# A change to a kernel

A Trainium2 kernel in Tile. Each change is traced through the code before it is run; then its result is given, and at the end why.

## The inputs

From the reference program:

~~~python
D_MODEL = 1024
BATCH = 1
SEQ = 256
DEPTH = 1
HGRN_HEADS = 8
HGRN_DK = D_MODEL // HGRN_HEADS
HGRN_DV = D_MODEL // HGRN_HEADS
HGRN_CHUNK = 64
MOBA_HEADS = 8
MOBA_HD = D_MODEL // MOBA_HEADS
MOBA_BLOCK = 256
MOBA_TOPK = 3
MOBA_QCHUNK = 16
ROPE_THETA = 10000.0
D_FF = ((8 * D_MODEL + 3 * 256 - 1) // (3 * 256)) * 256
N_PROJ = 2 * HGRN_HEADS * HGRN_DK + 2 * HGRN_HEADS * HGRN_DV + 3 * MOBA_HEADS * MOBA_HD + 2 * D_MODEL
DN_ALPHA = (2.0 * DEPTH) ** 0.25
DN_BETA = (8.0 * DEPTH) ** -0.25
LN_EPS = 1e-5
RMS_EPS = 1e-6
kernel_name = 'hybrid_hgrn2_moba_deepnorm'
_drawn_inputs = setup_inputs
def setup_inputs(seed: int = 0) -> dict:
    key = jax.random.key(seed)
    ks = jax.random.split(key, 16)
    def nrm(k, shape, scale):
        return jax.random.normal(k, shape, jnp.float32) * scale
    d_a = HGRN_HEADS * HGRN_DV
    d_b = MOBA_HEADS * MOBA_HD
    return {
        'x': nrm(ks[0], (BATCH, SEQ, D_MODEL), 1.0),
        'w_in': nrm(ks[1], (DEPTH, D_MODEL, N_PROJ), D_MODEL ** -0.5),
        'lb_logits': nrm(ks[2], (DEPTH + 1, HGRN_HEADS * HGRN_DK), 0.1),
        'hgrn_norm_w': 1.0 + nrm(ks[3], (DEPTH, d_a), 0.02),
        'w_branch_a': nrm(ks[4], (DEPTH, d_a, D_MODEL), d_a ** -0.5),
        'w_branch_b': nrm(ks[5], (DEPTH, d_b, D_MODEL), d_b ** -0.5),
        'b_gate': nrm(ks[6], (DEPTH, 2 * D_MODEL), 0.1),
        'w_out': nrm(ks[7], (DEPTH, D_MODEL, D_MODEL), D_MODEL ** -0.5 * DN_BETA),
        'ln1_w': 1.0 + nrm(ks[8], (DEPTH, D_MODEL), 0.02),
        'ln1_b': nrm(ks[9], (DEPTH, D_MODEL), 0.02),
        'w_ffn_in': nrm(ks[10], (DEPTH, D_MODEL, 2 * D_FF), D_MODEL ** -0.5),
        'w_ffn_down': nrm(ks[11], (DEPTH, D_FF, D_MODEL), D_FF ** -0.5 * DN_BETA),
        'ln2_w': 1.0 + nrm(ks[12], (DEPTH, D_MODEL), 0.02),
        'ln2_b': nrm(ks[13], (DEPTH, D_MODEL), 0.02),
    }
def setup_inputs(seed=0):
    import zlib
    import numpy as np
    out = dict(_drawn_inputs(seed))
    spreads = {}
    factors = {'lb_logits': 8.0,
     'hgrn_norm_w': 24.97,
     'b_gate': 7.994,
     'ln1_w': 2.88,
     'ln1_b': 2.726,
     'ln2_w': 24.012,
     'ln2_b': 22.881,
     'w_branch_b': 3.19}
    for name, (base, spread) in spreads.items():
        noise = np.random.default_rng([zlib.crc32(name.encode()), seed]).standard_normal(out[name].shape)
        drawn = base * np.exp(spread * noise) if base else spread * noise
        out[name] = jnp.asarray(drawn.astype(out[name].dtype))
    for name, factor in factors.items():
        out[name] = (out[name] * factor).astype(out[name].dtype)
    return out
~~~

## The kernel

This version passes the check below. Parts that the changes do not touch are left out, as marked.

~~~python
import math
from contextlib import ExitStack
import numpy as np
import concourse.bass as bass
import concourse.tile as tile
from concourse import mybir
from concourse._compat import with_exitstack
F32 = mybir.dt.float32
F32R = mybir.dt.float32r
U32 = mybir.dt.uint32
AF = mybir.ActivationFunctionType
ALU = mybir.AluOpType
PSUM = bass.MemoryType.PSUM
P = 128
T = 256
NT = T // P
D = 1024
KC = D // P
H = 8
FF = 2816
NF = FF // P
LEVELS = 7
ALPHA = 2.0 ** 0.25
LN_EPS = 1e-5
RMS_EPS = 1e-6
SCALE = P ** -0.5
NEG = -1e30
LOOKAHEAD = 3
WARM = 7
EARLY = 4
HOLD_IN = 2
KQ = 8
KW = 16
PRODUCTS = (11, "u1", "u2", "u3", 22, "u4", 21)
SUMS = (("u1", 11), ("u3", 12), ("u1", 12, "add"), ("u3", 22, "add"),
        ("u2", "u1"), ("u2", 22, "add"), ("u4", "u2"), ("u4", 21, "add"))
C_COS = 0
C_SIN = C_COS + T
C_CAUSAL = C_SIN + T
C_MASK = C_CAUSAL + 3 * P
C_END = C_MASK + LEVELS * P
ORDER = np.concatenate([np.arange(P), np.arange(T - 1, P - 1, -1)])
def shape_constants():
    c = np.zeros((P, C_END), np.float32)
    i = np.arange(P)
    c[:, C_CAUSAL:C_CAUSAL + P] = np.where(i[None, :] <= i[:, None], 0.0, NEG)
    c[:, C_CAUSAL + 2 * P:C_MASK] = np.where(i[None, :] >= i[:, None], 0.0, NEG)
    half = P // 2
    inv = np.float32(10000.0) ** (-np.arange(half, dtype=np.float32) / np.float32(half))
    ang = np.arange(T, dtype=np.float32)[:, None] * inv.astype(np.float32)[None, :]
    cos = np.cos(ang.astype(np.float64)).astype(np.float32)[ORDER].T
    sin = np.sin(ang.astype(np.float64)).astype(np.float32)[ORDER].T
    c[:, C_COS:C_COS + T] = np.concatenate([cos, cos], 0)
    c[:, C_SIN:C_SIN + T] = np.concatenate([-sin, sin], 0)
    for l in range(LEVELS):
        n = 2 ** l
        b, r = i >> (l + 1), (i >> l) & 1
        m = (b[:, None, None, None] == np.arange(64 // n)[None, :, None, None]) & \
            (r[:, None, None, None] == np.arange(2)[None, None, :, None]) & np.ones((1, 1, 1, n), bool)
        c[:, C_MASK + l * P:C_MASK + (l + 1) * P] = m.reshape(P, P)
    return np.concatenate([np.eye(P, dtype=np.float32), c], 1)
def plan():
    blocks, steps = [], []
    def block(*key):
        if key not in blocks:
            blocks.append(key)
        return blocks.index(key)
    def add(w, k0, kn, c0, n, held=False):
        steps.append((block(w, k0, kn, c0 if isinstance(c0, tuple) else (c0,), n), kn, held))
    def quarter(k0, b):
        i, j = divmod(b, 10)
        return block("w_ffn_down", k0 + (i - 1) * KQ // 2, KQ // 2, ((j - 1) * 512,), 512)
    def feat(w, c0, n):
        for c in range(c0, c0 + n, 256):
            add(w, 0, 8, c, 256)
    def tok(w, c0, n):
        for c in range(c0, c0 + n, 512):
            add(w, 0, 4, c, 512)
            add(w, 4, 4, c, 512)
    tok("w_in", 1024, 512)
    feat("w_in", 1536, 512)
    feat("w_in", 0, 1024)
    tok("w_in", 2048, 1024)
    feat("w_in", 3072, 1024)
    feat("w_in", 8192, 1024)
    feat("w_in", 7168, 1024)
    for c in range(2):
        feat("w_in", 5120 + c * 512, 512)
        feat("w_in", 4096 + c * 512, 512)
        tok("w_in", 6144 + c * 512, 512)
    feat("w_branch_a", 0, 1024)
    feat("w_branch_b", 0, 1024)
    for k in range(0, KC, 2):
        add("w_out", k, 2, 0, 1024)
    for j in range(0, EARLY, 2):
        for k in range(0, KC, 4):
            add("w_ffn_in", k, 4, (j * P, FF + j * P), 256, j < HOLD_IN)
    for j in range(EARLY, NF, 2):
        add("w_ffn_in", 0, 8, j * P, 256)
        add("w_ffn_in", 0, 8, FF + j * P, 256)
    for b in PRODUCTS:
        for k in range(0, KW, KQ):
            steps.append(((k, b) if isinstance(b, str) else quarter(k, b), KQ // 2, False))
    for k in range(KW, NF, 2):
        add("w_ffn_down", k, 2, 0, 1024)
    sums = [((k, op[0]), (k, op[1]) if isinstance(op[1], str) else quarter(k, op[1]), len(op) == 3)
            for op in SUMS for k in range(0, KW, KQ)]
    return blocks, steps, sums
@with_exitstack
def hybrid_layer_kernel(ctx: ExitStack, tc, x, xT, vecs, wts, ln1_w, ln1_b, ln2_w, ln2_b, consts, out):
    nc = tc.nc
    pool = lambda name, bufs, **kw: ctx.enter_context(tc.tile_pool(name=name, bufs=bufs, **kw))
    cp = pool("cp", 1)
# ... lines 114 to 119 left out
    klp = scan.enter_context(tc.tile_pool(name="klp", bufs=1))
    hd2 = scan.enter_context(tc.tile_pool(name="hd2", bufs=2))
    mm = pool("mm", 4, space=PSUM)
    aux = pool("aux", 4, space=PSUM)
    def slot(name, dt=F32):
        return big.tile([P, 2048], dt, tag="s8", name=name)
    def r32(ap):
        return ap.bitcast(F32)
    class Pair:
        def __init__(self, name):
            self.parts = [slot(f"{name}{i}", F32R).rearrange("p (k u t) -> p k u t", k=KC // 2, u=2)
                          for i in range(2)]
        def __getitem__(self, key):
            u, ks, ts = key
            if isinstance(ks, int):
                i, ks = divmod(ks, KC // 2)
            else:
                i, k0 = divmod(ks.start, KC // 2)
                ks = slice(k0, k0 + ks.stop - ks.start)
            return self.parts[i][:, ks, u, ts]
        def both(self, k):
            i, k = divmod(k, KC // 2)
            return self.parts[i][:, k, :, :]
    _, loads, sums = plan()
    mixed_weights = {}
    def source(at):
        if not isinstance(at, tuple):
            return wts[at]
        if at not in mixed_weights:
            mixed_weights[at] = tc.dram_tile([P, 2048], F32, name=f"{at[1]}_{at[0]}")
        return mixed_weights[at]
    ready = []
    state = {"next": 0}
    def split(dst_h, dst_l, src):
        nc.scalar.copy(dst_h, src)
        nc.vector.tensor_sub(dst_l, src, r32(dst_h))
    def ks_of(pieces):
        at = np.cumsum((0,) + tuple(pieces))
        return [slice(int(a), int(b)) for a, b in zip(at[:-1], at[1:])]
    def stage(pieces=None, eng=nc.vector):
        i = state["next"]
        if i >= len(loads):
            return
        state["next"] += 1
        at, k, held = loads[i]
        src = source(at).rearrange("p (k c) -> p k c", k=k)
        view = lambda z: z.rearrange("p (k c) -> p k c", k=k)
        home, tag = (late, "late") if state.get("four") and i % 4 == 0 else (wraw, "raw")
        raw = view(home.tile([P, 2048], F32, tag=tag, name=f"raw{i}"))
        if held:
            h, l = view(slot(f"wh{i}", F32R)), view(slot(f"wl{i}", F32R))
        else:
            h = view(whi.tile([P, 2048], F32R, tag="h", name=f"wh{i}"))
            l = view(wlo.tile([P, 2048], F32R, tag="l", name=f"wl{i}"))
        for ks in ks_of(pieces or (k,)):
            nc.sync.dma_start(raw[:, ks, :], src[:, ks, :])
            nc.scalar.copy(h[:, ks, :], raw[:, ks, :])
            yield
            eng.tensor_sub(l[:, ks, :], raw[:, ks, :], r32(h[:, ks, :]))
            yield
        ready.append((h, l))
    mark = cp.tile([P, 1], F32, tag="mark", name="mark")
    def sum_weights(behind):
        dst, src, add = sums.pop(0)
        tc.keep_in_program_order(nc.gpsimd.tensor_tensor(mark, behind, behind, op=ALU.add))
        more = dict(accum_op=ALU.add, max_dma_last_dim=2048) if add else {}
        tc.keep_in_program_order(nc.gpsimd.dma_start(source(dst), source(src), **more))
    def fetch(ahead=LOOKAHEAD):
        while state["next"] < len(loads) and len(ready) < 1 + ahead:
            list(stage())
        return ready.pop(0)
    def prefetch(n):
        for _ in range(n):
            list(stage())
    xTr = slot("xTr").rearrange("p (k t) -> p k t", k=KC)
    xTh = slot("xTh", F32R).rearrange("p (k t) -> p k t", k=KC)
    xTl = slot("xTl", F32R).rearrange("p (k t) -> p k t", k=KC)
    vec = cp.tile([P, 5 * H], F32, tag="vec", name="vec")
    ident = cp.tile([P, P], F32, tag="ident", name="ident")
    cst = klp.tile([P, C_END], F32, tag="cst", name="cst")
# ... lines 200 to 203 left out
    ones = klp.tile([P, P], F32R, tag="ones", name="ones")
    half = cp.tile([P, 4], F32, tag="half", name="half")
    nw = vec[:, 16:24]
    bg = vec[:, 24:40]
    lb = cp.tile([P, 2 * H], F32, tag="lb", name="lb")
    def lower_bounds():
        lbm = cp.tile([P, 4 * H], F32, tag="lbm", name="lbm")
        nc.vector.tensor_max(lbm[:, 0:H], vec[:, 0:H], vec[:, H:2 * H])
        nc.vector.tensor_sub(lbm[:, H:2 * H], vec[:, 0:H], lbm[:, 0:H])
        nc.vector.tensor_sub(lbm[:, 2 * H:3 * H], vec[:, H:2 * H], lbm[:, 0:H])
        lbe = cp.tile([P, 4 * H], F32, tag="lbe", name="lbe")
        nc.scalar.activation(lbe[:, 0:2 * H], lbm[:, H:3 * H], AF.Exp)
        nc.vector.tensor_add(lbe[:, 2 * H:3 * H], lbe[:, 0:H], lbe[:, H:2 * H])
        nc.vector.reciprocal(lbe[:, 3 * H:4 * H], lbe[:, 2 * H:3 * H])
        nc.vector.tensor_mul(lb[:, 0:H], lbe[:, 0:H], lbe[:, 3 * H:4 * H])
        nc.vector.tensor_scalar(lb[:, H:2 * H], lb[:, 0:H], -1.0, 1.0, op0=ALU.mult, op1=ALU.add)
    def feat_pair(name, ah=None, al=None):
        ah, al = (xTh, xTl) if ah is None else (ah, al)
        wh, wl = fetch()
        ps = mm.tile([P, 2, T], F32, tag="mm", name=name)
        for f in range(2):
            feat_steps(ps[:, f, :], wh, wl, f, ah, al, range(KC))
        return ps
    def feat_steps(ps, wh, wl, f, ah, al, ks, k0=0):
        wcol = slice(f * P, (f + 1) * P)
        for k in ks:
            kk = k0 + k
            nc.tensor.matmul(ps, wh[:, k, wcol], ah[:, kk, :], start=(kk == 0), stop=False)
            nc.tensor.matmul(ps, wh[:, k, wcol], al[:, kk, :], start=False, stop=False)
            nc.tensor.matmul(ps, wl[:, k, wcol], ah[:, kk, :], start=False, stop=(kk == KC - 1))
    def feat_first(pss, tiles):
        for q, (wh, wl) in enumerate(tiles):
            for k in range(4):
                for f, ps in enumerate(pss):
                    feat_steps(ps, wh, wl, f, xTh, xTl, (k,), 4 * q)
    def tok_chunk(name, evac):
        pss = [mm.tile([P, 512], F32, tag="mm", name=f"{name}_{t}") for t in range(NT)]
        for q in range(2):
            wh, wl = fetch()
            for t in range(NT):
                ts = slice(t * P, (t + 1) * P)
                for k in range(4):
                    kk = 4 * q + k
                    nc.tensor.matmul(pss[t], xTh[:, kk, ts], wh[:, k, :], start=(kk == 0), stop=False)
                    nc.tensor.matmul(pss[t], xTl[:, kk, ts], wh[:, k, :], start=False, stop=False)
                    nc.tensor.matmul(pss[t], xTh[:, kk, ts], wl[:, k, :], start=False, stop=(kk == KC - 1))
            yield
        for t in range(NT):
            evac(t, pss[t])
    halves = lambda z: z.rearrange("p (u h t) -> p u h t", u=NT, h=H)
    Fg, Kt, Qg = halves(slot("Fg")), halves(slot("Kt")), halves(slot("Qg"))
    by_half = lambda ps: ps.rearrange("p (u t) -> p u t", u=NT)
    def forget(h, ps):
        nc.scalar.activation(Kt[:, :, h, :], by_half(ps), AF.Sigmoid, scale=-1.0)
        nc.scalar.activation(Fg[:, :, h, :], by_half(ps), AF.Sigmoid)
        nc.vector.tensor_scalar(Fg[:, :, h, :], Fg[:, :, h, :], lb[:, H + h:H + h + 1], lb[:, h:h + 1],
                                op0=ALU.mult, op1=ALU.add)
    ET = mybir.EngineType
    with tc.manual_schedule(engines={ET.PE, ET.DVE, ET.Activation}):
        act = cp.tile([P, 2], F32, tag="act", name="act")
        nc.vector.memset(act, 0.0)
        nc.scalar.activation(act[:, 0:1], act[:, 1:2], AF.Exp)
        one = klp.tile([P, P], F32, tag="one", name="one")
        nc.vector.memset(one, 1.0)
        nc.scalar.copy(ones, one)
        warm = aux.tile([P, P], F32, tag="aux", name="warm")
        for _ in range(WARM):
            nc.tensor.matmul(warm, one, one, start=True, stop=True)
        nc.vector.memset(half, -0.5)
        for q in range(2):
            w = stage((1, 1, 1, 1))
            for k in range(4 * q, 4 * q + 4):
                nc.sync.dma_start(xTr[:, k, :], xT[:, k, :])
                split(xTh[:, k, :], xTl[:, k, :], xTr[:, k, :])
                next(w)
                next(w)
            list(w)
        nc.sync.dma_start(vec, vecs)
        hf0 = [aux.tile([P, T], F32, tag="aux", name=f"hf0{f}") for f in range(4)]
        feat_first(hf0, [ready.pop(0) for _ in range(2)])
        list(stage((4, 4)))
        lower_bounds()
        list(stage())
        for f in range(4):
            forget(f, hf0[f])
    for j in range(2, 4):
        ps = feat_pair(f"hf{j}")
        if j == 2:
            tc.keep_in_program_order(nc.sync.dma_start(ident, consts[:, :P]))
            tc.keep_in_program_order(nc.sync.dma_start(cst, consts[:, P:]))
        for f in range(2):
            forget(2 * j + f, ps[:, f, :])
    for j in range(4):
        ps = feat_pair(f"hq{j}")
        sg = hd2.tile([P, 2, T], F32, tag="sg", name=f"sgq{j}")
        nc.scalar.activation(sg, ps, AF.Sigmoid)
        for f in range(2):
            h = 2 * j + f
            nc.vector.scalar_tensor_tensor(Qg[:, :, h, :], by_half(ps[:, f, :]), lb[:, H + h:H + h + 1],
                                           by_half(sg[:, f, :]), op0=ALU.mult, op1=ALU.mult)
    hv = slot("hv").rearrange("p (t d) -> p t d", t=NT)
    hgs = slot("hgs").rearrange("p (h t) -> p h t", h=H)
    yah = slot("yah", F32R).rearrange("p (h t) -> p h t", h=H)
    yal = slot("yal", F32R).rearrange("p (h t) -> p h t", h=H)
    def free_view(ap, offset, dims):
        return bass.AP(ap.tensor, ap.offset + offset, [ap.ap[0]] + dims)
    def earlier(z, n, h0=0, nh=H):
        return free_view(z, h0 * P, [[P, nh], [2 * n, 64 // n], [H * P + n, NT], [1, n]])
    def later(z, n, h0=0, nh=H):
        return free_view(z, h0 * P + n, [[P, nh], [2 * n, 64 // n], [H * P - n, NT], [1, n]])
    def hgrn_steps():
        Qt, SD = halves(slot("Qt")), halves(slot("SD"))
        Tt = slot("Tt")
        nc.vector.tensor_mul(Qt, Qg, Fg)
        kq, kqh, kql = slot("kq"), slot("kqh", F32R), slot("kql", F32R)
        flat = lambda z: z.rearrange("p u h t -> p (u h t)")
        nc.vector.tensor_mul(kq, flat(Kt), flat(Qg))
        nc.scalar.copy(kqh, kq)
        nc.vector.tensor_sub(kql, kq, r32(kqh))
        for g in range(4):
            ps = aux.tile([P, 4, P], F32, tag="aux", name=f"sd{g}")
            cs = slice(g * 512, (g + 1) * 512)
            row = ps.rearrange("p h t -> p (h t)")
            nc.tensor.matmul(row, ones, kqh[:, cs], start=True, stop=False)
            nc.tensor.matmul(row, ones, kql[:, cs], start=False, stop=True)
            nc.vector.tensor_tensor(SD[:, g // 2, 4 * (g % 2):4 * (g % 2) + 4, :], ps,
                                    ident[:, None, :].to_broadcast([P, 4, P]), op=ALU.mult)
        yield
        tot, size = Fg, NT * H * P
        off = 0
        for l in range(LEVELS):
            n = 2 ** l
            nb = 64 // n
            KL = klp.tile([P, H, P], F32, tag="kl", name=f"kl{l}")
            nc.scalar.copy(KL.rearrange("p h (b u i) -> p h b u i", u=NT, i=n), earlier(Kt, n))
            for g in range(2):
                ps = aux.tile([P, 4, P], F32, tag="aux", name=f"sc{l}_{g}")
                for a in range(4):
                    h = 4 * g + a
                    nc.tensor.matmul(ps[:, a, :], KL[:, h, :], later(Qt, n, h, 1), start=True, stop=True)
                m = masks[:, l, :].rearrange("p (b u i) -> p b u i", u=NT, i=n)
                nc.vector.copy_predicated(later(SD, n, 4 * g, 4),
                                          m[:, None, :, :, :].to_broadcast([P, 4, nb, NT, n]),
                                          ps.rearrange("p a (b u i) -> p a b u i", u=NT, i=n))
            first = free_view(tot, 0, [[2, H * nb], [size // NT + 1, NT], [0, n]])
            second = free_view(tot, 1, [[2, H * nb], [size // NT - 1, NT], [0, n]])
            flat = lambda z: z.rearrange("p h b u i -> p (h b) u i")
            nc.vector.tensor_mul(flat(later(Qt, n)), flat(later(Qt, n)), first)
            nc.vector.tensor_mul(flat(earlier(Kt, n)), flat(earlier(Kt, n)), second)
            if l < LEVELS - 1:
                nxt = Tt[:, off:off + size // 2]
                nc.vector.tensor_mul(nxt, free_view(tot, 0, [[2, size // 2]]), free_view(tot, 1, [[2, size // 2]]))
                off += size // 2
                tot, size = nxt, size // 2
            yield
        SL = klp.tile([P, H, P], F32, tag="kl", name="SL")
        for g in range(2):
            ps = aux.tile([P, 4, P], F32, tag="aux", name=f"sc7_{g}")
            for a in range(4):
                nc.tensor.matmul(ps[:, a, :], Kt[:, 0, 4 * g + a, :], Qt[:, 1, 4 * g + a, :], start=True, stop=True)
            nc.scalar.copy(SL[:, 4 * g:4 * g + 4, :], ps)
        yield
        on = slot("on").rearrange("p (t d) -> p t d", t=NT)
        for g in range(2):
            for u in range(NT):
                ps = aux.tile([P, 4, P], F32, tag="aux", name=f"o{g}{u}")
                for a in range(4):
                    h = 4 * g + a
                    hd = slice(h * P, (h + 1) * P)
                    if u == 1:
                        nc.tensor.matmul(ps[:, a, :], SL[:, h, :], hv[:, 0, hd], start=True, stop=False)
                    nc.tensor.matmul(ps[:, a, :], SD[:, u, h, :], hv[:, u, hd], start=(u == 0), stop=True)
                sq = hd2.tile([P, 4, P], F32, tag="sg", name=f"sq{g}{u}")
                nc.scalar.activation(sq, ps, AF.Square)
                st = sm.tile([P, 12], F32, tag="ost", name=f"ost{g}{u}")
                nc.vector.reduce_sum(st[:, 0:4], sq, axis=mybir.AxisListType.X)
                nc.vector.tensor_scalar(st[:, 4:8], st[:, 0:4], 1.0 / P, RMS_EPS, op0=ALU.mult, op1=ALU.add)
                nc.gpsimd.tensor_tensor(st[:, 8:12], st[:, 4:8], half, op=ALU.pow)
                dst = on[:, u, g * 512:(g + 1) * 512].rearrange("p (a d) -> p a d", a=4)
                nc.vector.tensor_tensor(dst, ps, st[:, 8:12, None].to_broadcast([P, 4, P]), op=ALU.mult)
            yield
            for j in range(2):
                h0 = 4 * g + 2 * j
                pt = aux.tile([P, 2, T], F32, tag="aux", name=f"ot{g}{j}")
                for a in range(2):
                    for u in range(NT):
                        hd = slice((h0 + a) * P, (h0 + a + 1) * P)
                        nc.tensor.transpose(pt[:, a, u * P:(u + 1) * P], on[:, u, hd], ident)
                ya = hd2.tile([P, 2, T], F32, tag="sg", name=f"ya{g}{j}")
                nc.vector.tensor_mul(ya, pt, hgs[:, h0:h0 + 2, :])
                split(yah[:, h0:h0 + 2, :], yal[:, h0:h0 + 2, :], ya)
        yield
    class Steps:
        def __init__(self):
            self.gens = []
        def step(self, n=1):
            for _ in range(n):
                while self.gens:
                    try:
                        next(self.gens[0])
                        break
                    except StopIteration:
                        self.gens.pop(0)
        def drain(self):
            while self.gens:
                self.step()
    side = Steps()
    side.gens.append(hgrn_steps())
    side.step()
    for c in range(2):
        for _ in tok_chunk(f"hi{c}", lambda t, ps: nc.scalar.copy(hv[:, t, c * 512:(c + 1) * 512], ps)):
            side.step()
    for j in range(4):
        ps = feat_pair(f"hg{j}")
        sg = hd2.tile([P, 2, T], F32, tag="sg", name=f"sgg{j}")
        nc.scalar.activation(sg, ps, AF.Sigmoid)
        for f in range(2):
            h = 2 * j + f
            nc.vector.scalar_tensor_tensor(hgs[:, h, :], ps[:, f, :], nw[:, h:h + 1], sg[:, f, :],
                                           op0=ALU.mult, op1=ALU.mult)
        side.step()
    def gates(name, b0):
        g = slot(name).rearrange("p (c t) -> p c t", c=KC)
        for j in range(4):
            ps = feat_pair(f"{name}{j}")
            for f in range(2):
                c = 2 * j + f
                nc.scalar.activation(g[:, c, :], ps[:, f, :], AF.Sigmoid, bias=bg[:, b0 + c:b0 + c + 1])
            sum_weights(g[:, 2 * j, 0:1])
            side.step()
        return g
    gb = gates("gb", KC)
    ga = gates("ga", 0)
    side.drain()
    qT = slot("qT").rearrange("p (h t) -> p h t", h=H)
    kT = slot("kT").rearrange("p (h t) -> p h t", h=H)
    mv = slot("mv").rearrange("p (t d) -> p t d", t=NT)
    ybh = slot("ybh", F32R).rearrange("p (h t) -> p h t", h=H)
    ybl = slot("ybl", F32R).rearrange("p (h t) -> p h t", h=H)
    def rope_pair(nm, dst, j):
        ps = feat_pair(f"m{nm}{j}")
        hs = slice(2 * j, 2 * j + 2)
        bc = lambda z: z[:, None, :].to_broadcast([P, 2, T])
        tmp = hd2.tile([P, 2, T], F32, tag="sg", name=f"rt{nm}{j}")
        nc.scalar.copy(tmp[0:64], ps[64:P])
        nc.scalar.copy(tmp[64:P], ps[0:64])
        nc.vector.tensor_mul(dst[:, hs, :], ps, bc(cos))
        nc.gpsimd.tensor_mul(tmp, tmp, bc(sin))
        nc.gpsimd.tensor_add(dst[:, hs, :], dst[:, hs, :], tmp)
    def moba_head(h):
        ps = aux.tile([P, 3 * P], F32, tag="aux", name=f"s{h}")
        nc.tensor.matmul(ps[:, 0:P], qT[:, h, 0:P], kT[:, h, 0:P], start=True, stop=True)
        nc.tensor.matmul(ps[:, P:3 * P], qT[:, h, P:T], kT[:, h, :], start=True, stop=True)
        s = hd2.tile([P, 3 * P], F32, tag="ms", name=f"ms{h}")
        st = sm.tile([P, 8], F32, tag="st", name=f"st{h}")
        nc.vector.tensor_tensor(s, ps, causal, op=ALU.add)
        nc.vector.reduce_max(st[:, 0:1], s[:, 0:P], axis=mybir.AxisListType.X)
        nc.vector.reduce_max(st[:, 1:2], s[:, P:3 * P], axis=mybir.AxisListType.X)
        nc.vector.tensor_scalar(st[:, 2:4], st[:, 0:2], -SCALE, None, op0=ALU.mult)
        p = s
        nc.scalar.activation(p[:, 0:P], s[:, 0:P], AF.Exp, bias=st[:, 2:3], scale=SCALE, accum_out=st[:, 4:5])
        nc.scalar.activation(p[:, P:3 * P], s[:, P:3 * P], AF.Exp, bias=st[:, 3:4], scale=SCALE, accum_out=st[:, 5:6])
        nc.vector.reciprocal(st[:, 6:8], st[:, 4:6])
        nc.vector.tensor_scalar(p[:, 0:P], p[:, 0:P], st[:, 6:7], None, op0=ALU.mult)
        nc.vector.tensor_scalar(p[:, P:3 * P], p[:, P:3 * P], st[:, 7:8], None, op0=ALU.mult)
        yield
        pt = aux.tile([P, 3 * P], F32, tag="aux", name=f"pt{h}")
        for b in range(3):
            nc.tensor.transpose(pt[:, b * P:(b + 1) * P], p[:, b * P:(b + 1) * P], ident)
        pT = hd2.tile([P, 3 * P], F32, tag="pT", name=f"pT{h}")
        nc.scalar.copy(pT, pt)
        hd = slice(h * P, (h + 1) * P)
        po = aux.tile([P, T], F32, tag="aux", name=f"po{h}")
        nc.tensor.matmul(po, mv[:, 0, hd], pT[:, 0:T], start=True, stop=False)
        nc.tensor.matmul(po[:, P:T], mv[:, 1, hd], pT[:, 2 * P:3 * P], start=False, stop=True)
        split(ybh[:, h, :], ybl[:, h, :], po)
        yield
    def moba_heads(h0):
        heads = [moba_head(h) for h in range(h0, h0 + 4)]
        next(heads[0])
        for i in range(4):
            if i < 3:
                next(heads[i + 1])
            next(heads[i])
            yield
    for c in range(2):
        for j in range(2 * c, 2 * c + 2):
            rope_pair("k", kT, j)
            side.step()
        for j in range(2 * c, 2 * c + 2):
            rope_pair("q", qT, j)
            side.step()
        for _ in tok_chunk(f"mv{c}", lambda t, ps: nc.scalar.copy(mv[:, t, c * 512:(c + 1) * 512], ps)):
            side.step()
        side.gens.append(moba_heads(4 * c))
    for j in range(4):
        side.step()
        ps = feat_pair(f"za{j}", yah, yal)
        cs = slice(2 * j, 2 * j + 2)
        nc.vector.tensor_mul(ga[:, cs, :], ps, ga[:, cs, :])
    side.drain()
    scan.close()
    late = pool("late", 1)
    gate = pool("gate", 1)
    mTh = slot("mTh", F32R).rearrange("p (k t) -> p k t", k=KC)
    mTl = slot("mTl", F32R).rearrange("p (k t) -> p k t", k=KC)
    for j in range(4):
        ps = feat_pair(f"zb{j}", ybh, ybl)
        cs = slice(2 * j, 2 * j + 2)
        nc.vector.tensor_mul(gb[:, cs, :], ps, gb[:, cs, :])
        nc.vector.tensor_add(ga[:, cs, :], ga[:, cs, :], gb[:, cs, :])
        split(mTh[:, cs, :], mTl[:, cs, :], ga[:, cs, :])
    def bcast(name, w, b):
        t = slot(name).rearrange("p (a d) -> p a d", a=2)
        nc.gpsimd.dma_start(t[:, 0, :], w[0].partition_broadcast(P))
        nc.gpsimd.dma_start(t[:, 1, :], b[0].partition_broadcast(P))
        return t
    def rows_pass(parts, lhs, t, tiles, ktot, onto=False):
        ts = slice(t * P, (t + 1) * P)
        lh, ll = lhs
        for ps, n0 in parts:
            ns = slice(n0, n0 + ps.shape[1])
            for k0, wh, wl in tiles:
                for k in range(2):
                    kk = k0 + k
                    go = dict(skip_group_check=onto)
                    nc.tensor.matmul(ps, lh(kk)[:, ts], wh[:, k, ns], start=(kk == 0), stop=False, **go)
                    nc.tensor.matmul(ps, lh(kk)[:, ts], wl[:, k, ns], start=False, stop=False, **go)
                    nc.tensor.matmul(ps, ll(kk)[:, ts], wh[:, k, ns], start=False, stop=(kk == ktot - 1), **go)
    def layer_norm(name, t, parts, res, wb, r, store=None, made=()):
        stats = sm.tile([P, len(parts), 6], F32, tag="bst", name=f"{name}s{t}")
        for i, (ps, n0) in enumerate(parts):
            ns = slice(n0, n0 + ps.shape[1])
            if n0 // 512 in made:
                nc.vector.tensor_add(r[:, ns], r[:, ns], ps)
            else:
                nc.vector.scalar_tensor_tensor(r[:, ns], res[:, ns], ALPHA, ps, op0=ALU.mult, op1=ALU.add)
            nc.vector.bn_stats(stats[:, i, :], r[:, ns])
        ag = sm.tile([P, 4], F32, tag="bag", name=f"{name}a{t}")
# ... lines 543 to 554 left out
    def row_parts(name, widths, n0=0):
        parts = []
        for i, (p, w) in enumerate(widths):
            parts.append((p.tile([P, w], F32, tag="aux" if p is aux else "mm", name=f"{name}{i}"), n0))
            n0 += w
        return parts
# ... lines 561 to 565 left out
    ah, al = [], []
    def more_a():
        i = len(ah)
        ah.append(slot(f"ah{i}", F32R).rearrange("p (k t) -> p k t", k=KC))
        al.append(slot(f"al{i}", F32R).rearrange("p (k t) -> p k t", k=KC))
    more_a()
    araw = [slot("araw0").rearrange("p (k t) -> p k t", k=KC)]
    def norm1(t):
        layer_norm("n1", t, pss[t], xr[:, t, :], wb1, x1[:, t, :])
    def norm1_transpose(t):
        ts = slice(t * P, (t + 1) * P)
        for g in range(2):
            ps = mm.tile([P, 4, P], F32, tag="mm", name=f"x1t{t}{g}")
            for a in range(4):
                k = 4 * g + a
                nc.tensor.transpose(ps[:, a, :], x1[:, t, k * P:(k + 1) * P], ident)
            ks = slice(4 * g, 4 * g + 4)
            split(x1p[0, ks, ts], x1p[1, ks, ts], ps)
    class FfnEarly:
        def __init__(self, t, j, first, second):
            self.t, self.j, self.w = t, j, (first, second)
            self.ts = slice(t * P, (t + 1) * P)
            self.ps = mm.tile([P, 2, 256], F32, tag="mm", name=f"fe{j}{t}")
        def product(self, q):
            (wh, wl), ps, ts = self.w[q], self.ps, self.ts
            for k in range(4):
                kk = 4 * q + k
                nc.tensor.matmul(ps, x1p[0, kk, ts], wh[:, k, :], start=(kk == 0), stop=False)
                nc.tensor.matmul(ps, x1p[1, kk, ts], wh[:, k, :], start=False, stop=False)
                nc.tensor.matmul(ps, x1p[0, kk, ts], wl[:, k, :], start=False, stop=(kk == KC - 1))
        def silu(self):
            self.sg = gate.tile([P, 256], F32, tag=f"sg{self.j % 4}", name=f"se{self.j}{self.t}")
            nc.scalar.activation(self.sg, self.ps[:, 0, :], AF.Silu)
            nc.vector.tensor_mul(self.sg, self.sg, self.ps[:, 1, :])
        def transpose(self):
            pt = aux.tile([P, 2, P], F32, tag="aux", name=f"fet{self.j}{self.t}")
            for a in range(2):
                nc.tensor.transpose(pt[:, a, :], self.sg[:, a * P:(a + 1) * P], ident)
            js = slice(self.j, self.j + 2)
            nc.scalar.copy(araw[0][:, js, self.ts], pt)
            if self.t == 0:
                split(ah[0][:, js, self.ts], al[0][:, js, self.ts], pt)
# ... lines 608 to 642 left out
    def wide_pair(name, p, tag):
        wh, wl = fetch()
        pss = []
        for f in range(2):
            ps = p.tile([P, 2, T], F32, tag=tag, name=f"{name}{f}")
            wcol = slice(f * P, (f + 1) * P)
            for k in range(KC):
                nc.tensor.matmul(ps, wh[:, k, wcol], x1p.both(k), start=(k == 0), stop=False)
                nc.tensor.matmul(ps[:, 0, :], wl[:, k, wcol], x1p[0, k, slice(0, T)],
                                 start=False, stop=(k == KC - 1))
            pss.append(ps)
        return pss
    kept = gate.tile([P, 2, 512], F32, tag="kept", name="kept")
    unit = lambda z: z.rearrange("p (i k t) -> p i k t", i=4, k=KQ // 2)
    spare = []
    def mixed_a(n):
        if n == 0:
            spare.extend(unit(slot(f"s{x}", F32R)) for x in "hl")
            spare.append(unit(gate.tile([P, 2048], F32R, tag="sb", name="sb")))
# ... lines 662 to 673 left out
    def difference(n, m, part):
        if m == 0:
            return (ah, al)[part][n][:, 0:KQ // 2, P:T]
        if n == 0:
            return spare[part][:, m]
        return spare[part][:, 0] if m == 1 else spare[2][:, 2 * part + m - 2]
# ... lines 680 to 684 left out
        for _ in range(2 if sums and j > EARLY else 0):
# ... lines 686 to 711 left out
        go = dict(skip_group_check=n > 4)
# ... lines 713 to 724 left out
    lo, hi = slice(0, 512), slice(512, D)
# ... lines 726 to 730 left out
    for ps, p0 in pss[1][1:]:
        nc.scalar.copy(f[:, p0 - 512:p0 - 512 + ps.shape[1]], ps)
    px = mm.tile([P, 512], F32, tag="mm", name="px")
# ... lines 734 to 752 left out
_INS = ['x', 'xT', 'vecs', 'wts', 'ln1_w', 'ln1_b', 'ln2_w', 'ln2_b', 'consts']
def kernel(**inputs):
# ... lines 755 to 765 left out
        for w, k0, kn, c0, n in plan()[0]])
    nc = _bacc.Bacc("TRN2", target_bir_lowering=False, num_devices=1)
    arrays, args = {}, []
    for name in _INS:
        a = np.ascontiguousarray(given[name])
        arrays[f"in_{name}_dram"] = a
        args.append(nc.dram_tensor(f"in_{name}_dram", a.shape, mybir.dt.from_np(a.dtype), kind="ExternalInput").ap())
    args.append(nc.dram_tensor("out_0_dram", (T, D), F32, kind="ExternalOutput").ap())
# ... lines 774 to 780 left out
~~~

## The check

Each version is built for the chip and then run in the instruction-level simulator with its race detector on. The run must end, and the outputs must be finite and agree with the reference within bounds. A version can fail by a data race, a semaphore race, a deadlock, NaN or inf, wrong values, a read of memory that it has not written, or a refusal by the build. The simulator fills memory that was never written with NaN and refuses most reads of bytes that still belong to an earlier tile. Tile gives a tile its slot at its first write; tiles of one tag take their slots in the order in which the code first writes them, while other ready work may be reordered; a deadlock over slots is found when the kernel is built.

## Change 1, to the kernel above

~~~diff
--- before.py
+++ after.py
@@ -32,8 +32,10 @@
 KQ = 8
 KW = 16
 PRODUCTS = (11, "u1", "u2", "u3", 22, "u4", 21)
-SUMS = (("u1", 11), ("u3", 12), ("u1", 12, "add"), ("u3", 22, "add"),
-        ("u2", "u1"), ("u2", 22, "add"), ("u4", "u2"), ("u4", 21, "add"))
+GATE_PRODUCTS = (11, "u1", "u3", "u2", 21, 22, "u4")
+GATES_BEHIND = (0, 2, 4, 5)
+SUMS = (("u3", 12), ("u1", 11), ("u2", 11), ("u4", 21), ("u3", 22, "add"), ("u1", 12, "add"),
+        ("u2", "u3", "add"), ("u4", "u2", "add"))
 C_COS = 0
 C_SIN = C_COS + T
 C_CAUSAL = C_SIN + T
@@ -67,9 +69,13 @@
         return blocks.index(key)
     def add(w, k0, kn, c0, n, held=False):
         steps.append((block(w, k0, kn, c0 if isinstance(c0, tuple) else (c0,), n), kn, held))
-    def quarter(k0, b):
+    def quarter(w, k0, c0, b):
+        if isinstance(b, str):
+            return w, k0, c0, b
         i, j = divmod(b, 10)
-        return block("w_ffn_down", k0 + (i - 1) * KQ // 2, KQ // 2, ((j - 1) * 512,), 512)
+        return block(w, k0 + (i - 1) * KQ // 2, KQ // 2, (c0 + (j - 1) * 512,), 512)
+    def summed(*groups):
+        return [(quarter(*g, op[0]), quarter(*g, op[1]), len(op) == 3) for op in SUMS for g in groups]
     def feat(w, c0, n):
         for c in range(c0, c0 + n, 256):
             add(w, 0, 8, c, 256)
@@ -81,9 +87,11 @@
     feat("w_in", 1536, 512)
     feat("w_in", 0, 1024)
     tok("w_in", 2048, 1024)
-    feat("w_in", 3072, 1024)
     feat("w_in", 8192, 1024)
-    feat("w_in", 7168, 1024)
+    for n, b in enumerate(GATE_PRODUCTS):
+        steps.append((quarter("w_in", 0, 3072, b), KQ // 2, False))
+        if n in GATES_BEHIND:
+            feat("w_in", 7168 + 256 * GATES_BEHIND.index(n), 256)
     for c in range(2):
         feat("w_in", 5120 + c * 512, 512)
         feat("w_in", 4096 + c * 512, 512)
@@ -100,11 +108,10 @@
         add("w_ffn_in", 0, 8, FF + j * P, 256)
     for b in PRODUCTS:
         for k in range(0, KW, KQ):
-            steps.append(((k, b) if isinstance(b, str) else quarter(k, b), KQ // 2, False))
+            steps.append((quarter("w_ffn_down", k, 0, b), KQ // 2, False))
     for k in range(KW, NF, 2):
         add("w_ffn_down", k, 2, 0, 1024)
-    sums = [((k, op[0]), (k, op[1]) if isinstance(op[1], str) else quarter(k, op[1]), len(op) == 3)
-            for op in SUMS for k in range(0, KW, KQ)]
+    sums = summed(("w_in", 0, 3072)) + summed(*(("w_ffn_down", k, 0) for k in range(0, KW, KQ)))
     return blocks, steps, sums
 @with_exitstack
 def hybrid_layer_kernel(ctx: ExitStack, tc, x, xT, vecs, wts, ln1_w, ln1_b, ln2_w, ln2_b, consts, out):
@@ -146,7 +153,7 @@
         if not isinstance(at, tuple):
             return wts[at]
         if at not in mixed_weights:
-            mixed_weights[at] = tc.dram_tile([P, 2048], F32, name=f"{at[1]}_{at[0]}")
+            mixed_weights[at] = tc.dram_tile([P, 2048], F32, name=f"{at[3]}_{at[2]}_{at[1]}")
         return mixed_weights[at]
     ready = []
     state = {"next": 0}
@@ -217,13 +224,29 @@
         nc.vector.reciprocal(lbe[:, 3 * H:4 * H], lbe[:, 2 * H:3 * H])
         nc.vector.tensor_mul(lb[:, 0:H], lbe[:, 0:H], lbe[:, 3 * H:4 * H])
         nc.vector.tensor_scalar(lb[:, H:2 * H], lb[:, 0:H], -1.0, 1.0, op0=ALU.mult, op1=ALU.add)
-    def feat_pair(name, ah=None, al=None):
+    def feat_pair(name, ah=None, al=None, p=mm):
         ah, al = (xTh, xTl) if ah is None else (ah, al)
         wh, wl = fetch()
-        ps = mm.tile([P, 2, T], F32, tag="mm", name=name)
+        ps = p.tile([P, 2, T], F32, tag="mm" if p is mm else "aux", name=name)
         for f in range(2):
             feat_steps(ps[:, f, :], wh, wl, f, ah, al, range(KC))
         return ps
+    def block_product(ps, lh, ll, wh, wl, first=True, last=True):
+        for k in range(KQ // 2):
+            go = dict(skip_group_check=not (first and last))
+            nc.tensor.matmul(ps, lh[:, k, :], wh[:, k, :], start=first and k == 0, stop=False, **go)
+            nc.tensor.matmul(ps, lh[:, k, :], wl[:, k, :], start=False, stop=False, **go)
+            nc.tensor.matmul(ps, ll[:, k, :], wh[:, k, :], start=False, stop=k == KQ // 2 - 1, **go)
+    def differences(a, s, h, l):
+        for i, (n, m) in enumerate(((a(1, 0), a(1, 4)), (a(0, 0), a(1, 0)))):
+            nc.vector.tensor_sub(s[:, i], n, m)
+        split(h[:, 0:2], l[:, 0:2], s)
+        yield
+        nc.vector.tensor_sub(s[:, 0], a(0, 0), s[:, 0])
+        nc.vector.tensor_sub(s[:, 1], a(0, 4), s[:, 0])
+        split(h[:, 2:4], l[:, 2:4], s)
+        yield
+    mixed4 = lambda z: z.rearrange("p (i k t) -> p i k t", i=4, k=KQ // 2)
     def feat_steps(ps, wh, wl, f, ah, al, ks, k0=0):
         wcol = slice(f * P, (f + 1) * P)
         for k in ks:
@@ -301,10 +324,15 @@
             h = 2 * j + f
             nc.vector.scalar_tensor_tensor(Qg[:, :, h, :], by_half(ps[:, f, :]), lb[:, H + h:H + h + 1],
                                            by_half(sg[:, f, :]), op0=ALU.mult, op1=ALU.mult)
+        if j == 0:
+            xs = slot("xs")[:, 0:1024].rearrange("p (i k t) -> p i k t", i=2, k=KQ // 2)
+            xSh, xSl = mixed4(slot("xSh", F32R)), mixed4(slot("xSl", F32R))
+            mixing = differences(lambda t, k: xTr[:, k:k + 4, t * P:(t + 1) * P], xs, xSh, xSl)
+        if j in (1, 2):
+            next(mixing)
+        if j % 2:
+            sum_weights(Qg[:, 0, 2 * j, 0:1])
     hv = slot("hv").rearrange("p (t d) -> p t d", t=NT)
-    hgs = slot("hgs").rearrange("p (h t) -> p h t", h=H)
-    yah = slot("yah", F32R).rearrange("p (h t) -> p h t", h=H)
-    yal = slot("yal", F32R).rearrange("p (h t) -> p h t", h=H)
     def free_view(ap, offset, dims):
         return bass.AP(ap.tensor, ap.offset + offset, [ap.ap[0]] + dims)
     def earlier(z, n, h0=0, nh=H):
@@ -313,11 +341,10 @@
         return free_view(z, h0 * P + n, [[P, nh], [2 * n, 64 // n], [H * P - n, NT], [1, n]])
     def hgrn_steps():
         Qt, SD = halves(slot("Qt")), halves(slot("SD"))
-        Tt = slot("Tt")
         nc.vector.tensor_mul(Qt, Qg, Fg)
-        kq, kqh, kql = slot("kq"), slot("kqh", F32R), slot("kql", F32R)
         flat = lambda z: z.rearrange("p u h t -> p (u h t)")
-        nc.vector.tensor_mul(kq, flat(Kt), flat(Qg))
+        kq, kqh, kql = flat(Qg), slot("kqh", F32R), slot("kql", F32R)
+        nc.vector.tensor_mul(kq, flat(Kt), kq)
         nc.scalar.copy(kqh, kq)
         nc.vector.tensor_sub(kql, kq, r32(kqh))
         for g in range(4):
@@ -329,6 +356,7 @@
             nc.vector.tensor_tensor(SD[:, g // 2, 4 * (g % 2):4 * (g % 2) + 4, :], ps,
                                     ident[:, None, :].to_broadcast([P, 4, P]), op=ALU.mult)
         yield
+        Tt = slot("Tt")
         tot, size = Fg, NT * H * P
         off = 0
         for l in range(LEVELS):
@@ -363,7 +391,8 @@
                 nc.tensor.matmul(ps[:, a, :], Kt[:, 0, 4 * g + a, :], Qt[:, 1, 4 * g + a, :], start=True, stop=True)
             nc.scalar.copy(SL[:, 4 * g:4 * g + 4, :], ps)
         yield
-        on = slot("on").rearrange("p (t d) -> p t d", t=NT)
+        yah[:] = [slot("yah", F32R).rearrange("p (h t) -> p h t", h=H)]
+        yal[:] = [slot("yal", F32R).rearrange("p (h t) -> p h t", h=H)]
         for g in range(2):
             for u in range(NT):
                 ps = aux.tile([P, 4, P], F32, tag="aux", name=f"o{g}{u}")
@@ -379,8 +408,10 @@
                 nc.vector.reduce_sum(st[:, 0:4], sq, axis=mybir.AxisListType.X)
                 nc.vector.tensor_scalar(st[:, 4:8], st[:, 0:4], 1.0 / P, RMS_EPS, op0=ALU.mult, op1=ALU.add)
                 nc.gpsimd.tensor_tensor(st[:, 8:12], st[:, 4:8], half, op=ALU.pow)
-                dst = on[:, u, g * 512:(g + 1) * 512].rearrange("p (a d) -> p a d", a=4)
-                nc.vector.tensor_tensor(dst, ps, st[:, 8:12, None].to_broadcast([P, 4, P]), op=ALU.mult)
+                row = hgs[:, u, g * 512:(g + 1) * 512].rearrange("p (a d) -> p a d", a=4)
+                nc.vector.tensor_mul(row, row, ps)
+                for a in range(4):
+                    nc.scalar.mul(row[:, a, :], row[:, a, :], st[:, 8 + a:9 + a])
             yield
             for j in range(2):
                 h0 = 4 * g + 2 * j
@@ -388,10 +419,12 @@
                 for a in range(2):
                     for u in range(NT):
                         hd = slice((h0 + a) * P, (h0 + a + 1) * P)
-                        nc.tensor.transpose(pt[:, a, u * P:(u + 1) * P], on[:, u, hd], ident)
-                ya = hd2.tile([P, 2, T], F32, tag="sg", name=f"ya{g}{j}")
-                nc.vector.tensor_mul(ya, pt, hgs[:, h0:h0 + 2, :])
-                split(yah[:, h0:h0 + 2, :], yal[:, h0:h0 + 2, :], ya)
+                        nc.tensor.transpose(pt[:, a, u * P:(u + 1) * P], hgs[:, u, hd], ident)
+                for a in range(2):
+                    h = h0 + a
+                    nc.scalar.activation(yah[0][:, h, :], pt[:, a, :], AF.Copy, scale=nw[:, h:h + 1])
+                    nc.vector.scalar_tensor_tensor(yal[0][:, h, :], pt[:, a, :], nw[:, h:h + 1], r32(yah[0][:, h, :]),
+                                                   op0=ALU.mult, op1=ALU.subtract)
         yield
     class Steps:
         def __init__(self):
@@ -408,33 +441,62 @@
             while self.gens:
                 self.step()
     side = Steps()
+    yah, yal = [], []
     side.gens.append(hgrn_steps())
     side.step()
     for c in range(2):
-        for _ in tok_chunk(f"hi{c}", lambda t, ps: nc.scalar.copy(hv[:, t, c * 512:(c + 1) * 512], ps)):
+        for q in tok_chunk(f"hi{c}", lambda t, ps: nc.scalar.copy(hv[:, t, c * 512:(c + 1) * 512], ps)):
             side.step()
+        for _ in range(2):
+            sum_weights(hv[:, 0, c * 512:c * 512 + 1])
+    hgs = slot("hgs").rearrange("p (t d) -> p t d", t=NT)
+    lo, hi = slice(0, 512), slice(512, D)
+    def quad_stage(name, ah, al, sh, sl, dst, final):
+        plain = lambda t, k: (ah[:, k:k + KQ // 2, t * P:(t + 1) * P], al[:, k:k + KQ // 2, t * P:(t + 1) * P])
+        mixed = lambda i: (sh[:, i], sl[:, i])
+        b = [mm.tile([P, 512], F32, tag="mm", name=f"{name}{i}") for i in range(4)]
+        p = hd2.tile([P, 512], F32, tag="sg", name=f"{name}p")
+        block_product(b[0], *plain(0, 0), *fetch())
+        nc.scalar.copy(p, b[0])
+        yield
+        block_product(b[1], *mixed(0), *fetch())
+        nc.vector.tensor_sub(dst[:, 0, hi], b[1], p)
+        block_product(b[2], *mixed(1), *fetch())
+        nc.scalar.copy(dst[:, 1, hi], b[2])
+        yield
+        block_product(b[3], *mixed(2), *fetch())
+        nc.vector.tensor_sub(dst[:, 1, lo], p, b[3])
+        nc.vector.tensor_sub(dst[:, 1, hi], b[3], dst[:, 1, hi])
+        block_product(b[0], *plain(0, 4), *fetch(), first=False)
+        final(dst[:, 0, lo], b[0])
+        nc.vector.tensor_add(dst[:, 1, hi], dst[:, 1, hi], dst[:, 0, hi])
+        final(dst[:, 1, hi], dst[:, 1, hi])
+        yield
+        block_product(b[3], *mixed(3), *fetch(), first=False)
+        nc.vector.tensor_add(dst[:, 0, hi], dst[:, 0, hi], b[3])
+        final(dst[:, 0, hi], dst[:, 0, hi])
+        yield
+        block_product(b[2], *plain(1, 4), *fetch(), first=False)
+        nc.vector.tensor_add(dst[:, 1, lo], dst[:, 1, lo], b[2])
+        final(dst[:, 1, lo], dst[:, 1, lo])
+    def gate_pair(g, name, b0, j, p=mm):
+        ps = feat_pair(f"{name}{j}", p=p)
+        for f in range(2):
+            c = 2 * j + f
+            nc.scalar.activation(g[:, c, :], ps[:, f, :], AF.Sigmoid, bias=bg[:, b0 + c:b0 + c + 1])
+    gb = slot("gb").rearrange("p (c t) -> p c t", c=KC)
     for j in range(4):
-        ps = feat_pair(f"hg{j}")
-        sg = hd2.tile([P, 2, T], F32, tag="sg", name=f"sgg{j}")
-        nc.scalar.activation(sg, ps, AF.Sigmoid)
-        for f in range(2):
-            h = 2 * j + f
-            nc.vector.scalar_tensor_tensor(hgs[:, h, :], ps[:, f, :], nw[:, h:h + 1], sg[:, f, :],
-                                           op0=ALU.mult, op1=ALU.mult)
+        gate_pair(gb, "gb", KC, j)
+        if j % 2 == 0:
+            sum_weights(gb[:, 2 * j, 0:1])
         side.step()
-    def gates(name, b0):
-        g = slot(name).rearrange("p (c t) -> p c t", c=KC)
-        for j in range(4):
-            ps = feat_pair(f"{name}{j}")
-            for f in range(2):
-                c = 2 * j + f
-                nc.scalar.activation(g[:, c, :], ps[:, f, :], AF.Sigmoid, bias=bg[:, b0 + c:b0 + c + 1])
-            sum_weights(g[:, 2 * j, 0:1])
-            side.step()
-        return g
-    gb = gates("gb", KC)
-    ga = gates("ga", 0)
-    side.drain()
+    ga = slot("ga").rearrange("p (c t) -> p c t", c=KC)
+    hg = quad_stage("hg", xTh, xTl, xSh, xSl, hgs, lambda z, src: nc.scalar.activation(z, src, AF.Silu))
+    for j in range(4):
+        next(hg)
+        gate_pair(ga, "ga", 0, j, aux)
+        side.step()
+    list(hg)
     qT = slot("qT").rearrange("p (h t) -> p h t", h=H)
     kT = slot("kT").rearrange("p (h t) -> p h t", h=H)
     mv = slot("mv").rearrange("p (t d) -> p t d", t=NT)
@@ -498,9 +560,10 @@
         side.gens.append(moba_heads(4 * c))
     for j in range(4):
         side.step()
-        ps = feat_pair(f"za{j}", yah, yal)
+        ps = feat_pair(f"za{j}", yah[0], yal[0])
         cs = slice(2 * j, 2 * j + 2)
         nc.vector.tensor_mul(ga[:, cs, :], ps, ga[:, cs, :])
+        sum_weights(ga[:, 2 * j, 0:1])
     side.drain()
     scan.close()
     late = pool("late", 1)
@@ -511,6 +574,7 @@
         ps = feat_pair(f"zb{j}", ybh, ybl)
         cs = slice(2 * j, 2 * j + 2)
         nc.vector.tensor_mul(gb[:, cs, :], ps, gb[:, cs, :])
+        sum_weights(gb[:, 2 * j, 0:1])
         nc.vector.tensor_add(ga[:, cs, :], ga[:, cs, :], gb[:, cs, :])
         split(mTh[:, cs, :], mTl[:, cs, :], ga[:, cs, :])
     def bcast(name, w, b):
~~~

### Trace

1. Hunks in order.
 - The constants add `GATE_PRODUCTS` and `GATES_BEHIND`, and the entries of `SUMS` and their order change.
 - `plan` gives 4-part keys to mixed blocks. The `w_in` columns 3072..4095 become seven loads interleaved with the four `ga` loads.
 - `source` renames the DRAM tiles.
 - `feat_pair` takes a PSUM pool, and `block_product`, `differences` and `mixed4` are new.
 - The `hq` loop adds slots `xs`, `xSh`, `xSl` and two sums.
 - In `hgrn_steps`, `kq` lies in `Qg`, `Tt` moves, `on` disappears, and `yah`/`yal` become one-entry lists. The output is multiplied into `hgs`, now token-major.
 - The main stream adds four sums after the `hi` chunks, `quad_stage` over four `mm` banks, `gate_pair`, new loops for `gb` and `ga`, and drops `side.drain()`.
 - `za` uses the list entries, and `za` and `zb` add one sum per trip.

2. Does the new `SUMS` give the same matrices? u3 = 12 + 22 and u1 = 11 + 12. u2 = 11, then + u3, gives 11 + 12 + 22. u4 = 21 + u2. At `("u2", "u3", "add")`, u3 is already complete (entries 0 and 4), and u2 is complete before u4 takes it. The resulting matrices are unchanged.

3. Are the sums issued before their loads? There are 8 for `w_in`: `hq` j=1,3 gives 2, the two `hi` chunks give 4, and `gb` j=0,2 gives 2, so 8 in all. With `LOOKAHEAD = 3`, the fetch for `gb0` stages up to `gb3`, `gb1` stages 11, `gb2` stages `ga0`, and `gb3` stages u1. By then all eight sums have been written in program order, so u1, u3, u2 and u4 are each staged after their last addition. `za` and `zb` issue 8 more, and the remaining 8 of the 16 for `w_ffn_down` fall to the partly unseen FFN loop.

4. Load order against fetch order: loads run 11, ga0, u1, u3, ga1, u2, 21, ga2, 22, ga3, u4. Consumption: the first `next(hg)` takes 11, then ga0; the second takes u1 and u3, then ga1; the third takes u2 and 21, then ga2; the fourth takes 22, then ga3; `list(hg)` takes u4. They match.

5. Is the algebra of `quad_stage` right? `differences` gives S0 = A21−A22, S1 = A11−A21, S2 = A11−A21+A22, S3 = A12−S2.
 - `dst[0,lo]` = A11·B11 + A12·B21.
 - `dst[1,hi]` = S2·u2 − S1·u3 + S0·u1 − A11·B11 = A21·B12 + A22·B22.
 - `dst[0,hi]` = S0·u1 − A11·B11 + S2·u2 + S3·B22 = A11·B12 + A12·B22.
 - `dst[1,lo]` = A11·B11 − S2·u2 + S1·u3 + A22·u4 = A21·B11 + A22·B21.
 All four are right. `b[3]` is read for `dst[1, lo]` and `dst[1, hi]` before its second accumulation.

6. PSUM: each `b[i]` is [P,512] fp32, one bank, and all four `mm` slots are held. `gate_pair(..., aux)` and the scan's tiles use `aux`, so nothing asks for a fifth `mm` slot until `rope_pair`, after `list(hg)`. A later `first=False` product has no start; per the Trainium skill's PSUM page, a matmul without `first_mm` adds where the bit is set, and the earlier product set it on every column. This closes.

7. `differences` is advanced at j=1 and j=2, so both halves are emitted. `xTr` was written in the opening block. Its operands are [P,4,128], and `xs` is [P,2,4,128]. `kq` over `Qg` is an elementwise in-place product, and the `behind` reads of `Qg` come earlier in program order. The `s8` slot count lies in left-out lines, so no total can be formed.

8. `nw` scale: `nc.scalar.activation(..., AF.Copy, scale=nw[:, h:h+1])` uses a [P,1] scale, which the skill's ScalarE page allows. After the transpose, features sit on partitions, so `nw` by head column is right.

9. Who writes `hgs` before the scan reads it? Formerly the scan wrote `on` first and used `hgs` only at `ya`, after the four `hg` pairs. Now the scan does `nc.vector.tensor_mul(row, row, ps)` with `row = hgs[:, u, g * 512:(g + 1) * 512]`. The writers are only inside `quad_stage`. The question is when the generator reaches this line.

10. The yields of `hgrn_steps`: step 1 ends after the `sd` part; steps 2 to 8 end after levels 0 to 6 (`LEVELS = 7`); step 9 ends after `SL`; step 10 assigns `yah`/`yal` and runs g=0 for u=0 and u=1, up to the next yield.

11. The calls: `side.step()` straight after the append is step 1. `tok_chunk` yields twice per c, so the two chunks give steps 2 to 5 (levels 0 to 3). The `gb` loop has one step per j, giving steps 6, 7, 8 (levels 4, 5, 6) and 9 (`SL`). `Steps.step` makes one `next` and breaks, so no call is skipped.

12. Next is the `ga` loop at j=0. `next(hg)` runs only `block_product(b[0], ...)` and `nc.scalar.copy(p, b[0])`, then yields; no `dst` is written. `gate_pair(ga, "ga", 0, 0, aux)` follows. Then `side.step()` is step 10, whose first `row` is `hgs[:, 0, 0:512]`.

13. Could another line have written it? `hgs = slot("hgs")` allocates only. The first `dst` write is `dst[:, 0, hi]`, in the second `next(hg)` at j=1. `dst[:, 0, lo]` comes in the third and `dst[:, 1, lo]` in `list(hg)`, after the loop. So both g=0 rows are read with no producer in program order.

14. Might the scheduler put the `quad_stage` writes ahead? Dependencies are derived from the order of the code, so the later `final(dst[:, 0, lo], b[0])` is ordered behind this read rather than before it. The read has no earlier write to wait for, and the tile takes its slot at this very instruction, in bytes either never written or last held by another tile.

15. Remaining: steps 11 to 13 at j=1..3 continue with the transposes of g=0 and with g=1, again ahead of finished `hgs`. `yah[0]` is filled before `za`, so the list form holds. `scan.close()` still follows a drain.

16. Weighing: the product algebra, the PSUM use and the DRAM sums hold. The fault certain on every schedule is the in-place multiply on `hgs` at scan step 10, one `next(hg)` into the quad stage. The simulator is expected to refuse that read as unwritten or stale bytes; NaN downstream or wrong values would be the later shape of the same fault. A slot deadlock is only possible, since the slot count is unseen. The forecast is a read of memory not yet written by its tile.

Verdict before the run: it reads memory that it has not written, or goes out of bounds (chance of passing: 4 in 100).

### Result

The version read memory that it had not written, or went out of bounds.

~~~text
RuntimeError: Attempt to read data for sbuf tensor hgs_925 (id: 85) accessed memory that's potentially conflicting with
  - Fg_95 (line 132, id: 16)
~~~

## Trying a fix

Steps 9 to 14 found it: `hgs_925` (id 85) is the tile the scan multiplies at its tenth step, and `Fg_95` (id 16), line 132, is the tile whose bytes it meets. The output part must follow `list(hg)`; draining there restores the drain dropped before `qT`.

~~~diff
--- before.py
+++ after.py
@@ -496,6 +496,6 @@
         next(hg)
         gate_pair(ga, "ga", 0, j, aux)
-        side.step()
     list(hg)
+    side.drain()
     qT = slot("qT").rearrange("p (h t) -> p h t", h=H)
     kT = slot("kT").rearrange("p (h t) -> p h t", h=H)
~~~

The `gb` loop leaves the scan after `SL`, so every read of `hgs` in the scan now follows its four finished quarters. When `yah` and `yal` are first written, `xSh` and `xSl` are dead, leaving nine `s8` tiles live against eleven needed later in the passing kernel. The four `mm` banks are free and the scan uses `aux`. The risk is a second fault that this read hid, in the new products, sums or left-out lines; a pass is more likely. Chance of passing: 82 in 100.

The patched version passed the check.

The run confirms that the multiply on `hgs` was the only fault the check met; it counts no live `s8` slots, and the patched version was not run on a chip. The patch cures the fault, since step 10 now comes after `list(hg)`. It gives up interleaving the remaining scan steps with the `ga` loop. Dropping `side.step()` alone would leave those steps to the rope loop; no run tested that.

## Why change 1 failed

The rule that decides comes from the check's statement: most reads of bytes that still belong to an earlier tile are refused. Before the change the scan wrote its own tile `on` and took `hgs` only at `ya`, in step 11, when the four `hg` pairs, each with one `side.step()`, had already filled it.

A chip would be harmed: by the code, it would multiply stale bytes into the branch (not run).

The trace in hindsight. Steps 10 to 13 decided it. The step count (1, 4, 4, then the tenth at j=0) recounts correctly, and so do the algebra of step 5 and the load order of step 4. Steps 13 and 15 are false in part. Step 13 puts `dst[:, 1, lo]` in `list(hg)`: its first write, `nc.vector.tensor_sub(dst[:, 1, lo], p, b[3])`, is in the third `next(hg)`, and only its last two are in `list(hg)`. All come after the read at j=0, so the conclusion of step 13 holds. Step 15 says "steps 11 to 13 at j=1..3 continue with the transposes of g=0 and with g=1". Step 11 does the transposes of g=0 and the rows of g=1, step 12 does the transposes of g=1, and step 13 only ends the generator.

Step 7 left the slot count open because of left-out lines, and step 16 called a slot deadlock only possible. The result settles that the build went through to the simulator, and the pass of the patched version shows no slot deadlock there either. Of the two kinds of bytes that step 14 allows, the message shows the second, bytes of an earlier tile.

To carry over. When a generator that is advanced by counted `step()` calls comes to use a tile that another generator fills, count the calls up to its first read and set them against the `next()` call that makes the last write of those columns.
